# A change to a kernel

A Trainium2 kernel in raw Bass. Each change is traced through the code before it is run; then its result is given, and at the end why.

## The inputs

From the reference program:

~~~python
D_MODEL = 1024
BATCH = 1
SEQ = 512
DEPTH = 2
DEC_BATCH = 8
DEC_SEQ = 8
PAST_LEN = 512
PAGE_SIZE = 128
N_A_LAYERS = DEPTH // 2
N_B_LAYERS = DEPTH - N_A_LAYERS
HGRN_EXPAND = 128
H_A = D_MODEL // HGRN_EXPAND
DK_A = HGRN_EXPAND
DV_A = D_MODEL // H_A
CHUNK_A = 64
H_B = 16
HD_B = D_MODEL // H_B
Q_BLOCK = 128
D_FF = 4 * D_MODEL
EPS = 1e-6
SB_BIAS_INIT = -6.0
kernel_name = 'yoco_hgrn2_stickbreaking_decoder_step'
_drawn_inputs = setup_inputs
def setup_inputs(seed: int = 0) -> dict:
    key = jax.random.key(seed)
    ks = jax.random.split(key, 24)
    f32 = jnp.float32
    n_pages = PAST_LEN // PAGE_SIZE
    n_used = DEC_BATCH * n_pages
    n_pool = n_used + max(n_used // 4, 1)
    nrm = jax.random.normal
    page_table = jax.random.permutation(ks[0], n_pool)[:n_used].reshape(DEC_BATCH, n_pages).astype(jnp.int32)
    return {
        'x_prompt': nrm(ks[1], (BATCH, SEQ, D_MODEL), f32),
        'x_sample': nrm(ks[2], (DEC_BATCH, DEC_SEQ, D_MODEL), f32),
        'state_hgrn': 0.5 * nrm(ks[3], (N_A_LAYERS, DEC_BATCH, H_A, DK_A, DV_A), f32),
        'cache_k': nrm(ks[4], (n_pool, PAGE_SIZE, H_B, HD_B), f32),
        'cache_v': nrm(ks[5], (n_pool, PAGE_SIZE, H_B, HD_B), f32),
        'page_table': page_table,
        'lb_logits': 0.5 * nrm(ks[6], (N_A_LAYERS + 1, D_MODEL), f32),
        'w_in_a': nrm(ks[7], (N_A_LAYERS, D_MODEL, 4 * D_MODEL), f32) * D_MODEL ** -0.5,
        'g_onorm_a': 1.0 + 0.02 * nrm(ks[8], (N_A_LAYERS, D_MODEL), f32),
        'w_out_a': nrm(ks[9], (N_A_LAYERS, D_MODEL, D_MODEL), f32) * D_MODEL ** -0.5,
        'w_kv': nrm(ks[10], (D_MODEL, 2 * D_MODEL), f32) * D_MODEL ** -0.5,
        'g_kv': 1.0 + 0.02 * nrm(ks[11], (D_MODEL,), f32),
        'w_q_b': nrm(ks[12], (N_B_LAYERS, D_MODEL, D_MODEL), f32) * D_MODEL ** -0.5,
        'w_out_b': nrm(ks[13], (N_B_LAYERS, D_MODEL, D_MODEL), f32) * D_MODEL ** -0.5,
        'sb_bias': SB_BIAS_INIT + 0.1 * nrm(ks[19], (N_B_LAYERS, H_B), f32),
        'w_up': nrm(ks[14], (DEPTH, D_MODEL, D_FF), f32) * D_MODEL ** -0.5,
        'w_down': nrm(ks[15], (DEPTH, D_FF, D_MODEL), f32) * D_FF ** -0.5,
        'g_mix': 1.0 + 0.02 * nrm(ks[16], (DEPTH, D_MODEL), f32),
        'g_mlp': 1.0 + 0.02 * nrm(ks[17], (DEPTH, D_MODEL), f32),
        'g_final': 1.0 + 0.02 * nrm(ks[18], (D_MODEL,), f32),
    }
def setup_inputs(seed=0):
    import zlib
    import numpy as np
    out = dict(_drawn_inputs(seed))
    spreads = {}
    factors = {'g_onorm_a': 15.601,
     'g_kv': 21.85,
     'sb_bias': 64.0,
     'g_final': 24.414,
     'g_mlp': 4.853,
     'w_q_b': 8.0,
     'w_out_b': 8.0}
    for name, (base, spread) in spreads.items():
        noise = np.random.default_rng([zlib.crc32(name.encode()), seed]).standard_normal(out[name].shape)
        drawn = base * np.exp(spread * noise) if base else spread * noise
        out[name] = __import__('jax').numpy.asarray(drawn.astype(out[name].dtype))
    for name, factor in factors.items():
        out[name] = (out[name] * factor).astype(out[name].dtype)
    return out
~~~

## The kernel

This version passes the check below. Parts that the changes do not touch are left out, as marked.

~~~python
from contextlib import ExitStack
import concourse.bass as bass
from concourse import mybir
from concourse.alu_op_type import AluOpType as ALU
ACT = mybir.ActivationFunctionType
F32 = mybir.dt.float32
F32R = mybir.dt.float32r
U32 = mybir.dt.uint32
I32 = mybir.dt.int32
P = 128
DM = 1024
NB = DM // P
SEQ = 512
NSEQ = 8
NEW = 8
SMP = NSEQ * NEW
T = SEQ + SMP
HALF = T // 2
CH = 128
NCH = SEQ // CH
H_B = 16
HD = DM // H_B
NPAIR = H_B // 2
# ... lines 24 to 39 left out
    def __init__(self, sem, base=0, i=0, per=0):
        self.sem, self.base, self.i, self.per, self.k = sem, base, i, per, 0
# ... lines 42 to 49 left out
def yoco_step(nc, x_prompt, x_sample, state_hgrn, cache_k, cache_v, page_table, lb_logits, w_in_a,
# ... lines 51 to 53 left out
    with ctx:
# ... lines 55 to 71 left out
        ident = sb("ident", [P, P])
# ... lines 73 to 92 left out
        hT = sb("hT", [P, NB, T])
        wraw0, whi0, wlo0 = sb("wraw0", [P, 8, 256]), sb("whi0", [P, 8, 256], F32R), sb("wlo0", [P, 8, 256], F32R)
# ... lines 95 to 101 left out
        xb_hi = sb("xb_hi", [P, NB, T], F32R)
        xb_lo = sb("xb_lo", [P, NB, T], F32R)
# ... lines 104 to 134 left out
        (uh1, Am1, KT, zbS, tlS, RS, pastO, newE, newO, QB, Oc, kvn, zbN, tlN, qnew, bias_neg) = arena(
            xa_at, [("uh1", [P, 1280], F32R), ("Am1", [P, 1280], F32), ("KT", [P, NPAIR, 2, P], F32),
                    ("zbS", [P, 512], F32), ("tlS", [P, 512], F32), ("RS", [P, 512], F32), ("pastO", [P, NPAIR, SMP], F32),
                    ("newE", [P, NPAIR, SMP], F32), ("newO", [P, NPAIR, SMP], F32), ("QB", [P, NPAIR, 4 * NEW], F32),
                    ("Oc", [P, P], F32), ("kvn", [P, 2, P], F32), ("zbN", [SMP, 2, SMP], F32),
                    ("tlN", [P, 2, SMP], F32), ("qnew", [P, 2, SMP], F32), ("bias_neg", [P, 2, P], F32)])
# ... lines 141 to 150 left out
        acc = [ps(f"acc{s}", [P, 2, 512]) for s in range(2)]
        pL = ps("pL", [P, 2, 512])
# ... lines 153 to 155 left out
        TB, ZB = acc[1][:, 0, :], acc[1][:, 1, :]
# ... lines 157 to 161 left out
        def sem(name):
            return ctx.enter_context(nc.semaphore(name))
        raw_landed = [sem(f"raw_landed{s}") for s in range(2)]
        hi_done = sem("hi_done")
        lo_done = sem("lo_done")
        unit_done = sem("unit_done")
        acc_free = [sem(f"acc_free{a}") for a in range(2)]
# ... lines 169 to 207 left out
        kv_hi, kv_lo, kv_done, kv_free, kv_stored = (sem(n) for n in ("kv_hi", "kv_lo", "kv_done", "kv_free", "kv_stored"))
        B_full, R_full, N_free, AV_full, AV_free = (sem(n) for n in ("B_full", "R_full", "N_free", "AV_full", "AV_free"))
        B_free = [sem(f"B_free{b}") for b in range(2)]
        k_hi, q_hi, q_new, kq_lo, soft, sp_done, u_hi, u_lo, la_done, a_done = (sem(n) for n in (
            "k_hi", "q_hi", "q_new", "kq_lo", "soft", "sp_done", "u_hi", "u_lo", "la_done", "a_done"))
        n_dve, n_act, n_pe = sem("n_dve"), sem("n_act"), sem("n_pe")
        row_chain, qb_zero, QB_ready = sem("row_chain"), sem("qb_zero"), sem("QB_ready")
        kp_landed = [sem(f"kp_landed{n}") for n in range(2)]
        vp_landed = sem("vp_landed")
# ... lines 217 to 223 stand in the diff
        U_Q = U_MLP0 + 2 * FCH * NB
        U_OB = U_Q + NB
        U_MLP1 = U_OB + NB
        U_END = U_MLP1 + 2 * FCH * NB
        X_F, X_N0, X_HG, X_N1 = 0, 2 * NB, 3 * NB, 4 * NB
        X_HID0 = 5 * NB
        X_Q = X_HID0 + FCH * NB
        X_KV = X_Q + NB
        X_OB = X_KV + NB
        X_N3 = X_OB + NB
        X_HID1 = X_N3 + NB
        n_norm = {"mlp0": 0, "mix1": 1, "mlp1": 2, "final": 3}
        n_app = {"first": 0, "mix0": 2, "mlp0": 3, "q": 4, "kv": 5, "mlp1": 6}
# ... lines 237 to 246 left out
        def accv(a):
            return acc[a][:, :, 0:HALF]
# ... lines 249 to 254 left out
        def _(sp):
            def panel(s, Pn, halves, first=False):
                if not first:
                    sp.wait_ge(lo_done, Pn - 1)
                for dst, src in halves:
                    sp.dma_start(dst, src).then_inc(raw_landed[s], 16)
# ... lines 261 to 313 left out
            def kv_store(j):
                sp.wait_ge(B_free[0], 4 * j + 1)
                sp.dma_start(k_out[:, :, bass.ds(j * P, P)], kr[:]).then_inc(kv_stored, 16)
                sp.wait_ge(B_free[1], 4 * j + 1)
                sp.dma_start(v_out[:, :, bass.ds(j * P, P)], vr[:]).then_inc(kv_stored, 16)
                sp.wait_ge(N_free, j + 1)
                sp.dma_start(k_sample.rearrange("s n h d -> (s n) (h d)")[:, bass.ds(j * P, P)], kvn[0:SMP, 0, :]
                             ).then_inc(kv_stored, 16)
                sp.dma_start(v_sample.rearrange("s n h d -> (s n) (h d)")[:, bass.ds(j * P, P)], kvn[0:SMP, 1, :]
                             ).then_inc(kv_stored, 16)
            def ob_weights(a):
                wait(sp, kv_lo, 2 * NPAIR + a - 1)
                if a:
                    sp.wait_ge(raw_landed[0], 8 * U_OB + 16)
# ... lines 328 to 339 left out
            sp.wait_ge(lo_done, U_OB // 2 - 1)
# ... lines 341 to 344 left out
            sp.wait_ge(lo_done, U_OB // 2)
# ... lines 346 to 351 left out
            sp.wait_ge(unit_done, U_OB)
# ... lines 353 to 379 left out
            sp.wait_ge(kv_stored, 64 * NPAIR)
            sp.wait_ge(state_stored, 32 * NB)
        @block.gpsimd
        def _(pool):
            chain = Count(pool_chain)
            def link(ins):
                pool.wait_ge(pool_chain, chain.inc(ins))
# ... lines 387 to 402 left out
            def split_low_panel(s, Pn):
                pool.wait_ge(hi_done, Pn)
                for k in range(0, 8, 2):
                    ins = pool.tensor_tensor(wlo[s][:, k:k + 2, :], wraw[s][:, k:k + 2, :],
# ... lines 407 to 445 left out
            def split_low_unit(a):
                cols = slice(a * P, (a + 1) * P)
                for k in range(0, 8, 4):
                    ins = pool.tensor_tensor(wlo0[:, k:k + 4, cols], wraw0[:, k:k + 4, cols],
# ... lines 450 to 478 left out
        def _(act):
# ... lines 480 to 702 left out
            def mlp(Ub, Hb, Xh):
                def hidden(c):
                    with act.Fori(0, 2) as i:
                        for s in range(2):
                            for a in range(2):
                                n = Hb + NB * c + 4 * i + 2 * s + a
                                act.wait_ge(acc_free[a], Ub // 2 + 8 * c + 2 * i + s + 2)
# ... lines 710 to 723 left out
            def kv_blocks(m0, m1):
                for m in range(m0, m1):
                    act.wait_ge(unit_done, U_Q)
                    act.activation(xb_hi[:, m, :], hT[:, m, :], ACT.Copy, scale=gT[:, GKV + m:GKV + m + 1]).then_inc(n_hi, 1)
# ... lines 728 to 737 left out
            def kv_split(j, a):
# ... lines 739 to 741 left out
                act.activation(whi0[:, :, cols], wraw0[:, :, cols], ACT.Copy).then_inc(kv_hi, 1)
            def ob_split(a):
                cols = slice(a * P, (a + 1) * P)
                act.wait_ge(raw_landed[0], 8 * U_OB + 16 * a + 16)
                act.wait_ge(kv_done, 2 * NPAIR + a - 1)
                act.activation(whi0[:, :, cols], wraw0[:, :, cols], ACT.Copy).then_inc(hi_done if a else kv_hi, 1)
            def ob_high(m):
                act.wait_ge(AV_free, m + 1)
                act.activation(xb_hi[:, m, 0:SEQ], attn_o[:, m, 0:SEQ], ACT.Copy).then_inc(ao_hi, 1)
# ... lines 751 to 774 left out
            def new_factor(j):
                act.wait_ge(n_dve, 6 * j + 5)
                for hh in range(2):
                    rows = slice(64 * hh, 64 * hh + 64)
                    act.activation(newE[rows, bass.ds(j, 1), :].rearrange("p a t -> p (a t)"),
                                   ZB[rows, P + SMP * hh:P + SMP * hh + SMP], ACT.Exp, scale=-1.0).then_inc(n_act, 1)
            def new_weights(j):
                act.wait_ge(n_dve, 6 * j + 5)
                act.activation(AN[0:SMP], zbN[:], ACT.Exp).then_inc(n_act, 1)
            def softplus(j, n):
                g, hh = divmod(n, 2)
                act.wait_ge(B_free[hh], 4 * j + 2 + g)
                wait(act, u_lo, 6 * j + n - 3)
                soft3(Am[hh][:, GCOL[g]:GCOL[g] + GW[g]], tl[n % 4][:, 0:GW[g]], 18 * j + 3 * n, soft)
            def u_high(j, n):
                g, hh = divmod(n, 2)
                act.wait_ge(sp_done, 6 * j + n + 1)
                wait(act, R_full, 7 * j)
                act.activation(uh[hh][:, GCOL[g]:GCOL[g] + GW[g]], tl[n % 4][:, 0:GW[g]], ACT.Copy).then_inc(u_hi, 1)
            def weights(j, n):
                g, hh = divmod(n, 2)
                Av = Am[hh][:, GCOL[g]:GCOL[g] + GW[g]]
                act.wait_ge(la_done, 6 * j + n + 1)
                act.activation(Av, Av, ACT.Exp).then_inc(a_done, 1)
# ... lines 799 to 805 left out
            def pair(j, weights_in):
# ... lines 807 to 811 left out
                softplus(j, 2)
                new_factor(j)
                u_high(j, 0)
                new_weights(j)
                softplus(j, 3)
                u_high(j, 1)
                u_high(j, 2)
                weights_in(0)
                u_high(j, 3)
                t_copy(j + 1, 4)
                softplus(j, 4)
                t_copy(j + 1, 6)
                softplus(j, 5)
                past_soft(j + 1)
                u_high(j, 4)
                weights(j, 0)
                weights(j, 1)
                weights(j, 2)
                u_high(j, 5)
                k_high(j + 1)
                past_weights(j + 1)
                weights(j, 3)
                weights(j, 4)
                weights_in(1)
                q_new_rows(j + 1)
                weights(j, 5)
# ... lines 838 to 865 stand in the diff
                act.activation(xb_hi[:, :, SEQ:T], attn_o[:, :, SEQ:T], ACT.Copy).then_inc(os_hi, 1)
                ob_high(NB - 1)
            act.wait_ge(unit_done, U_OB - 2)
            for a in range(2):
                kv_split(0, a)
            t_copy(0, 0)
            t_copy(0, 2)
# ... lines 873 to 882 left out
            with act.Fori(1, NPAIR - 2) as j:
                pair(j, lambda a: kv_split(j + 2, a))
            pair(NPAIR - 2, ob_split)
            last_pair(NPAIR - 1)
            act.wait_ge(kv_stored, 64 * NPAIR)
            last_and_norm(U_OB // 2, U_OB, n_norm["mlp1"], n_app["mlp1"], GMLP1)
            mlp(U_MLP1, FCH * NB, X_HID1)
            def last_blocks(m0, m1):
                call, ready = n_norm["final"], h_block(U_END - NB)
                for m in range(m0, m1):
                    ready(m)
                    act.activation(nrm[:, m, :], hT[:, m, :], ACT.Square).then_inc(n_sq, 1)
# ... lines 895 to 897 left out
            def half_square(side, m):
                act.wait_ge(half_added, 2 * side + m - MB + 1)
                act.activation(nrm[:, m, Y_SIDE[side]], hT[:, m, Y_SIDE[side]], ACT.Square).then_inc(half_sq, 1)
# ... lines 901 to 938 left out
        def _(dve):
# ... lines 940 to 944 left out
            dve.memset(eps_t[:], EPS).then_inc(acc_free[0], 1)
            dve.memset(x_ss[:], 1.0).then_inc(dve_const, 1)
            dve.memset(Amat[:], 0.0).then_inc(acc_free[1], 1)
# ... lines 948 to 951 left out
            dve.tensor_copy(hT[:, :, SEQ:T], pM[:].rearrange("p (m t) -> p m t", t=SMP)).then_inc(xT_read, 1)
# ... lines 953 to 968 left out
            def first_low(hf, m0, m1):
                cols = slice(*F_COLS[hf])
                for m in range(m0, m1):
                    dve.wait_ge(n_hi, NB * hf + m + 1)
# ... lines 973 to 994 left out
            for q in range(2):
                ks = slice(4 * q, 4 * q + 4)
                dve.tensor_tensor(wlo0[:, ks, P:2 * P], wraw0[:, ks, P:2 * P], whi0[:, ks, P:2 * P].bitcast(F32), ALU.subtract
                                  ).then_inc(first_lo if q == 0 else lo_done, 1)
            def panel_low(s, Pn):
                dve.wait_ge(hi_done, Pn)
                dve.tensor_tensor(wlo[s][:], wraw[s][:], whi[s][:].bitcast(F32), ALU.subtract).then_inc(lo_done, 1)
            dve.wait_ge(x_rs_done, 2)
            for c in range(NCH + 1):
                dve.tensor_scalar(diag[:, c, :], ident[:], x_rs[:, c:c + 1], None, ALU.mult).then_inc(diag_done, 1)
# ... lines 1005 to 1009 left out
            def lower_bounds():
                dve.wait_ge(lbs_act, 1)
                dve.tensor_tensor(small[:, 0:NB], small[:, 2 * NB:3 * NB], small[:, 3 * NB:4 * NB], ALU.add).then_inc(lbs, 1)
# ... lines 1013 to 1019 left out
            def add_square(call, m):
# ... lines 1021 to 1023 left out
                dve.tensor_tensor(nrm[:, 0, :], nrm[:, 0, :], nrm[:, m, :], ALU.add).then_inc(n_tot, 1)
            def first_gate(dst, a, n, unit):
                dve.wait_ge(unit_done, unit)
                if unit == 1:
                    for hf, (c0, c1) in enumerate(F_COLS):
                        last = dve.tensor_tensor(dst[:, c0:c1], acc[a][:, hf, 0:c1 - c0], rstd[:, c0:c1], ALU.mult)
                    last.then_inc(acc_free[a], 1)
                else:
                    dve.tensor_tensor(t2v(dst), accv(a), t2v(rstd), ALU.mult).then_inc(acc_free[a], 1)
                dve.wait_ge(acc_free[a], (unit - 1) // 2 + 2)
# ... lines 1034 to 1108 left out
            def states(p):
                dve.wait_ge(lev_up, 21 * p + 21)
                dve.wait_ge(L_full, 14 * p + 11)
                for n in range(NCH):
# ... lines 1113 to 1117 left out
                    ins = dve.scalar_tensor_tensor(out=S[:, n, :], in0=S[:, n - 1, :], scalar=tot[-1][:, n:n + 1], in1=kv,
                                                   op0=ALU.mult, op1=ALU.add)
                    ins.then_inc(s_chain if n < NCH - 1 else L_free[0], 1)
            def sample_states(p):
                dve.wait_ge(sn_scaled, p + 1)
                for n in range(2):
                    dve.wait_ge(L_full, 14 * p + 12 + n)
                    dve.tensor_tensor(Sn[:, 4 * n:4 * n + 4, :], Sn[:, 4 * n:4 * n + 4, :],
                                      pL[:, 1 - n, :].rearrange("p (s v) -> p s v", v=P), ALU.add).then_inc(L_free[1 - n], 1)
# ... lines 1127 to 1137 left out
            def out_partial(m):
                hv = hT[:, m, :].rearrange(tok2, a=2)
                dve.wait_ge(part_full, m + 1)
                dve.tensor_tensor(hv, hv, accv(m), ALU.add).then_inc(part_added, 1)
            def last_head_out():
# ... lines 1143 to 1148 left out
                dve.tensor_tensor(oh[:, 0:HALF], t2[:, 0:HALF], rstd[:, 0:HALF], ALU.mult).then_inc(tail_out, 1)
# ... lines 1150 to 1156 left out
                dve.tensor_tensor(oh[:, HALF:T], t2[:, HALF:T], rstd[:, HALF:T], ALU.mult).then_inc(tail_out, 1)
# ... lines 1158 to 1240 left out
            dve.tensor_copy(rstd[:, 0:SEQ], pL[:, 0, :]).then_inc(rs0_read, 1)
            dve.tensor_copy(rstd[:, SEQ:T], pL[:, 1, 0:SMP]).then_inc(rs0_read, 1)
# ... lines 1243 to 1267 left out
            def add_to_h(Ub):
                with dve.Fori(0, 4) as i:
                    for a in range(2):
                        hv = hT[:, bass.ds(2 * i + a, 1), :].rearrange("p o (a b) -> p (o a) b", a=2)
                        dve.wait_ge(unit_done, Ub + 2 * i + a + 1)
                        dve.tensor_tensor(hv, hv, accv(a), ALU.add).then_inc(acc_free[a], 1)
            def add_to_h_last(Ub, call, app=None, g=None):
                for m in range(NB):
                    hv = hT[:, m, :].rearrange(tok2, a=2)
# ... lines 1277 to 1295 stand in the diff
                        scaled_low(app, g, m - 1, xa_hi, xa_lo)
                    if m > 1:
                        add_square(call, m - 1)
                if g is not None:
                    scaled_low(app, g, NB - 1, xa_hi, xa_lo)
                add_square(call, NB - 1)
            add_to_h_last(U_OUT, n_norm["mlp0"], n_app["mlp0"], GMLP0)
            def mlp(Ub, Hb, call, hid_hi_t, hid_lo_t, next_norm, next_app=None, next_g=None):
                def hidden(c):
                    with dve.Fori(0, 4) as i:
                        for a in range(2):
                            n = Hb + NB * c + 2 * i + a
                            hb = bass.ds(2 * i + a, 1)
                            dve.wait_ge(unit_done, Ub + 16 * c + 2 * i + a + 1)
                            dve.wait_ge(sqr_done, n + 1)
                            dve.scalar_tensor_tensor(out=t2v(relu_t[a]), in0=accv(a), scalar=0.0, in1=t2v(rstd), op0=ALU.max,
                                                     op1=ALU.mult).then_inc(acc_free[a], 1)
# ... lines 1313 to 1315 left out
                with dve.Fori(0, FCH - 1) as c:
                    hidden(c)
                    add_to_h(Ub + 16 * c + 8)
# ... lines 1319 to 1324 left out
            dve.tensor_reduce(row_bias[:], bias_m[:], mybir.AxisListType.X, ALU.add).then_inc(row_chain, 1)
# ... lines 1326 to 1331 left out
            for m in range(NB):
                dve.wait_ge(unit_done, U_Q + m + 1)
                dve.tensor_tensor(qT[:, m, :].rearrange(tok2, a=2), accv(m % 2), t2v(rstd), ALU.mult).then_inc(acc_free[m % 2], 1)
# ... lines 1335 to 1350 left out
            def kv_copy(j, a):
# ... lines 1352 to 1356 left out
                dve.tensor_tensor((kf, vf)[a][:, 0:T].rearrange(tok2, a=2), accv(0), t2v(rstd), ALU.mult).then_inc(kv_free, 1)
# ... lines 1358 to 1365 left out
            def k_rows(j):
                wait(dve, kv_stored, 64 * j)
                dve.wait_ge(B_full, 8 * j + 1)
                dve.tensor_copy(kr[:], pL[:, 0, :].rearrange("p (c f) -> p c f", f=P)).then_inc(B_free[0], 1)
            def v_rows(j):
                wait(dve, AV_full, j)
                dve.wait_ge(B_full, 8 * j + 2)
                dve.tensor_copy(vr[:], pL[:, 1, :].rearrange("p (c f) -> p c f", f=P)).then_inc(B_free[1], 1)
            def new_rows(j):
                dve.wait_ge(R_full, 7 * j + 1)
                wait(dve, n_pe, 2 * j)
                dve.tensor_copy(kvn[0:SMP], pM[0:SMP, 0:2 * P].rearrange("p (n f) -> p n f", f=P)).then_inc(N_free, 1)
            def new_logits(j):
                dve.wait_ge(R_full, 7 * j + 1)
                wait(dve, n_pe, 2 * j)
                dve.scalar_tensor_tensor(out=zbN[:], in0=pM[0:SMP, 2 * P:3 * P].rearrange("p (h t) -> p h t", t=SMP),
                                         scalar=SCALE, in1=neg_s[:].rearrange("p (a t) -> p a t", a=1).to_broadcast(
                                             [SMP, 2, SMP]), op0=ALU.mult, op1=ALU.add).then_inc(n_dve, 1)
                dve.wait_ge(n_dve, 6 * j + 1)
                for hh in range(2):
                    ins = dve.tensor_scalar(zbN[:, hh, :], zbN[:, hh, :], bias_h[0:SMP, bass.ds(2 * j + hh, 1)], None, ALU.add)
                    ins.then_inc(n_dve, 1)
            def new_sp(j):
                dve.wait_ge(n_dve, 6 * j + 3)
                dve.wait_ge(n_act, 6 * j + 3)
                dve.scalar_tensor_tensor(out=tlN[0:SMP], in0=zbN[:], scalar=0.0, in1=tlN[0:SMP], op0=ALU.max, op1=ALU.add
                                         ).then_inc(n_dve, 1)
            def new_sub(j):
                dve.wait_ge(n_pe, 2 * j + 1)
                dve.tensor_tensor(zbN[:], zbN[:], ZB[0:SMP, 0:P].rearrange("p (h t) -> p h t", t=SMP), ALU.subtract
                                  ).then_inc(n_dve, 1)
            def new_out(j):
                dve.wait_ge(n_pe, 2 * j + 2)
                for hh in range(2):
                    rows = slice(64 * hh, 64 * hh + 64)
                    ins = dve.tensor_copy(newO[rows, bass.ds(j, 1), :].rearrange("p a t -> p (a t)"),
                                          ZB[rows, 2 * P + SMP * hh:2 * P + SMP * hh + SMP])
                ins.then_inc(n_dve, 1)
            def logits_in(j, n):
                g, hh = divmod(n, 2)
                dve.wait_ge(B_full, 8 * j + n + 3)
                wait(dve, AV_full, j)
                if g == 0:
                    dve.wait_ge(bias_ready, j + 1)
                nd = len(GROUPS[g])
                c0, c1, c2 = GCOL[g], GCOL[g] + nd * P, GCOL[g] + GW[g]
                dve.scalar_tensor_tensor(out=Am[hh][:, c0:c1].rearrange("p (b t) -> p b t", t=P),
                                         in0=pL[:, hh, 0:nd * P].rearrange("p (b t) -> p b t", t=P), scalar=SCALE,
                                         in1=bias_neg[:, hh:hh + 1, :].to_broadcast([P, nd, P]), op0=ALU.mult, op1=ALU.add)
                dve.tensor_scalar(Am[hh][:, c1:c2], pL[:, hh, nd * P:GW[g]], SCALE, bias_h[:, bass.ds(2 * j + hh, 1)],
                                  ALU.mult, ALU.add).then_inc(B_free[hh], 1)
            def sp_add(j, n):
                g, hh = divmod(n, 2)
                tv = tl[n % 4][:, 0:GW[g]]
                dve.wait_ge(soft, 18 * j + 3 * n + 3)
                dve.wait_ge(B_free[hh], 4 * j + 2 + g)
                dve.scalar_tensor_tensor(out=tv, in0=Am[hh][:, GCOL[g]:GCOL[g] + GW[g]], scalar=0.0, in1=tv, op0=ALU.max,
                                         op1=ALU.add).then_inc(sp_done, 1)
            def u_low(j, n):
                g, hh = divmod(n, 2)
                cols = slice(GCOL[g], GCOL[g] + GW[g])
                dve.wait_ge(u_hi, 6 * j + n + 1)
                dve.wait_ge(sp_done, 6 * j + n + 1)
                dve.tensor_tensor(ul[hh][:, cols], tl[n % 4][:, 0:GW[g]], uh[hh][:, cols].bitcast(F32), ALU.subtract
                                  ).then_inc(u_lo, 1)
            def minus_later(j, n):
                g, hh = divmod(n, 2)
                Av = Am[hh][:, GCOL[g]:GCOL[g] + GW[g]]
                dve.wait_ge(R_full, 7 * j + n + 2)
                dve.tensor_tensor(Av, Av, pM[:, 0:GW[g]], ALU.subtract).then_inc(la_done, 1)
# ... lines 1436 to 1440 left out
            def past_logits(s):
                dve.wait_ge(zS_full, 2 * s + 2)
                wait(dve, zS_act, 4 * s)
                dve.tensor_scalar(zbS[:], ZB, SCALE, row_bias[:, 0:1], ALU.mult, ALU.add).then_inc(zS_dve, 1)
# ... lines 1445 to 1449 left out
            def past_later(s):
                wait(dve, O_full, s)
                dve.wait_ge(zS_dve, 4 * s + 2)
                dve.tensor_tensor_scan(RS[:, ::-1], ones[:, 0:1].to_broadcast([P, 512]), tlS[:, ::-1],
                                       0.0, ALU.mult, ALU.add).then_inc(zS_dve, 1)
                dve.wait_ge(zS_dve, 4 * s + 3)
                dve.tensor_tensor(zbS[:], zbS[:], RS[:], ALU.subtract).then_inc(zS_dve, 1)
            def past_AT(s):
                dve.wait_ge(AT_full, s + 1)
                dve.tensor_copy(AT[:], TB).then_inc(AT_done, 1)
            def past_out_even(s):
                dve.wait_ge(O_full, s + 1)
                wait(dve, fin_full, s)
                dve.tensor_scalar(Oc[:], ZB[:, 0:P], even_odd[:, 0:1], None, ALU.mult).then_inc(O_dve, 1)
            def past_out_odd(s):
                dve.wait_ge(O_full, s + 1)
                dve.wait_ge(O_dve, 2 * s + 1)
                dve.scalar_tensor_tensor(out=Oc[:], in0=ZB[:, P:2 * P], scalar=even_odd[:, 1:2], in1=Oc[:], op0=ALU.mult,
                                         op1=ALU.add).then_inc(O_dve, 1)
            def past_store(s):
                dve.wait_ge(fin_full, s + 1)
                for hh in range(2):
                    rows = slice(64 * hh, 64 * hh + 64)
                    dve.tensor_copy(pastO[rows, :, bass.ds(NEW * s, NEW)],
                                    ZB[rows, 2 * P:3 * P].rearrange("p (j c) -> p j c", c=2 * NEW)[:, :, hh * NEW:(hh + 1) * NEW]
                                    ).then_inc(fin_free, 1)
            def attn_out(j):
                dve.wait_ge(AV_full, j + 1)
                dve.wait_ge(kq_lo, 2 * j + 2)
# ... lines 1479 to 1484 stand in the diff
                v_rows(j)
                new_rows(j)
                if first:
                    k_low(0)
                    q_low(0)
                    past_out_even(0)
                new_logits(j)
                if first:
                    past_out_odd(0)
                logits_in(j, 0)
                t_copy(j + 1, 1)
                logits_in(j, 1)
                past_store(j)
                new_sp(j)
                logits_in(j, 2)
                sp_add(j, 0)
                new_sub(j)
                queries(j + 1)
                t_copy(j + 1, 3)
                logits_in(j, 3)
                sp_add(j, 1)
                sp_add(j, 2)
                u_low(j, 0)
                new_out(j)
                kv_copy(j + 1, 0)
                sp_add(j, 3)
                u_low(j, 1)
                logits_in(j, 4)
                minus_later(j, 0)
                t_copy(j + 1, 5)
                logits_in(j, 5)
                t_copy(j + 1, 7)
                minus_later(j, 1)
                u_low(j, 2)
                past_logits(j + 1)
                u_low(j, 3)
                sp_add(j, 4)
                minus_later(j, 2)
                sp_add(j, 5)
                past_sp(j + 1)
                u_low(j, 4)
                minus_later(j, 3)
                past_later(j + 1)
                u_low(j, 5)
                minus_later(j, 4)
                past_AT(j + 1)
                k_low(j + 1)
                minus_later(j, 5)
                kv_copy(j + 1, 1)
# ... lines 1534 to 1587 stand in the diff
                dve.wait_ge(os_hi, 1)
                dve.tensor_tensor(xb_lo[:, :, SEQ:T], attn_o[:, :, SEQ:T], xb_hi[:, :, SEQ:T].bitcast(F32), ALU.subtract
# ... lines 1590 to 1595 stand in the diff
            dve.memset(kf[:, T:SEQ + P], 0.0)
            dve.memset(kvn[SMP:P], 0.0)
            dve.memset(tlN[SMP:P], 0.0)
            t_copy(0, 3)
            dve.wait_ge(qb_zero, 1)
            queries(0)
            t_copy(0, 5)
            t_copy(0, 7)
# ... lines 1604 to 1610 left out
            with dve.Fori(1, NPAIR - 1) as j:
                pair(j, False)
            last_pair(NPAIR - 1)
            add_to_h_last(U_OB, n_norm["mlp1"], n_app["mlp1"], GMLP1)
            mlp(U_MLP1, FCH * NB, n_norm["mlp1"], xb_hi, xb_lo, None)
            def rows_out(m):
                dve.wait_ge(yT_full, m + 1)
                dve.tensor_copy(y_rows[:, 0:NCH, m * P:(m + 1) * P], pL[:, m % 2, :].rearrange("p (c f) -> p c f", f=P))
                dve.tensor_copy(y_rows[:, NCH, m * P:(m + 1) * P], (pM, pO)[m % 2][:, 0:P]).then_inc(yT_read, 1)
            for m in range(MB):
# ... lines 1621 to 1625 left out
                dve.wait_ge(unit_done, U_END - NB + m + 1)
                dve.tensor_tensor(hv, hv, accv(m % 2), ALU.add).then_inc(acc_free[m % 2], 1)
            def half_add(side, m):
                cols = Y_SIDE[side]
                dve.wait_ge(half_done, 2 * side + m - MB + 1)
                dve.tensor_tensor(hT[:, m, cols], hT[:, m, cols], acc[m % 2][:, side, 0:HALF], ALU.add).then_inc(half_added, 1)
# ... lines 1632 to 1647 left out
            dve.tensor_tensor(nrm[:, 0, 2 * P:T], nrm[:, 0, 2 * P:T], nrm[:, MB, 2 * P:T], ALU.add).then_inc(n_tot, 1)
# ... lines 1649 to 1659 left out
        def _(pe):
            def unit(s, a, Pn, x_hi, x_lo, Xb):
                unit_part(s, a, Pn, x_hi, x_lo, Xb, 0, 8)
            def unit_part(s, a, Pn, x_hi, x_lo, Xb, k0, k1):
                if k0 == 0:
                    pe.wait_ge(acc_free[a], Pn + 1)
# ... lines 1666 to 1672 left out
                if k1 == 8:
                    last.then_inc(unit_done, 1)
            def panel(s, Pn, x_hi, x_lo, Xb):
                pe.wait_ge(lo_done, Pn + 1)
                for a in range(2):
                    unit(s, a, Pn, x_hi, x_lo, Xb)
# ... lines 1679 to 1703 left out
            def first_half(hf, k0, k1):
                c0, c1 = F_COLS[hf]
                for k in range(k0, k1):
                    pe.wait_ge(x_ready, NB * hf + k + 1)
# ... lines 1708 to 1711 left out
                if (hf, k1) == (1, 8):
                    last.then_inc(unit_done, 1)
            pe.wait_ge(acc_free[0], 1)
# ... lines 1715 to 1731 left out
            def values_T(p):
                bank_free(0, p)
                pe.wait_ge(acc_free[0], 2 * p + 3)
# ... lines 1735 to 1858 left out
            def out_slice(m, k, halves, first, last, ready):
                s, a = divmod(m, 2)
                pe.wait_ge(x_ready, ready)
                for n, (w, x) in enumerate(((whi, xb_hi), (whi, xb_lo), (wlo, xb_hi))):
                    for hf, dst in halves:
                        ins = pe.matmul(dst, w[s][:, k, a * P:(a + 1) * P], x[:, k, hf * HALF:(hf + 1) * HALF],
                                        start=(first and n == 0), stop=(last and n == 2))
                return ins
# ... lines 1867 to 1872 left out
            def out_fill(n0, n1):
                for n in range(n0, n1):
# ... lines 1875 to 1884 left out
                    ins = out_slice(m, k, acc_halves(m % 2), k == 0, k == (NB - 1 if m > 1 else NB - 2), X_HG + k + 1)
# ... lines 1886 to 1942 left out
            def keys_transposed(j):
                wait(pe, B_free[0], 4 * j)
# ... lines 1945 to 1948 left out
            def values_transposed(j):
                wait(pe, B_free[1], 4 * j)
                wait(pe, la_done, 6 * j)
                pe.wait_ge(q_new, 2 * j + 2)
                pe.wait_ge(kv_free, 2 * j + 2)
                for c in range(NCH):
                    last = pe.transpose(pL[:, 1, c * P:(c + 1) * P], vf[:, c * P:(c + 1) * P], ident[:])
                last.then_inc(B_full, 1)
# ... lines 1957 to 1961 left out
            def logits(j, g):
                for hh in range(2):
                    pe.wait_ge(B_free[hh], 4 * j + 1 + g)
                if g == 0:
                    pe.wait_ge(kq_lo, 2 * j + 2)
                for kb, c0 in GROUPS[g]:
                    w = SEQ - kb * P
                    for m, (k, q) in enumerate(((khi, qhi), (khi, qlo), (klo, qhi))):
                        for hh in range(2):
                            rows = slice(64 * hh, 64 * hh + 64)
                            last = pe.matmul(pL[:, hh, c0:c0 + w], k[rows, kb * P:(kb + 1) * P], q[rows, kb * P:SEQ],
                                             start=(m == 0), stop=(m == 2))
                            if kb == GROUPS[g][-1][0] and m == 2:
                                last.then_inc(B_full, 1)
            def later_sums(j, n):
                g, hh = divmod(n, 2)
                wait(pe, la_done, 6 * j + n)
                if n == 0:
                    pe.wait_ge(N_free, j + 1)
                    pe.wait_ge(n_dve, 6 * j + 1)
                pe.wait_ge(u_lo, 6 * j + n + 1)
                for kb, c0 in GROUPS[g]:
                    for k2 in range(kb, NCH):
                        w = SEQ - k2 * P
                        c = c0 + (k2 - kb) * P
                        for u in (uh[hh], ul[hh]):
                            last = pe.matmul(pM[:, c:c + w], (tri_r if k2 == kb else ones_r)[:],
                                             u[:, UOFF[k2]:UOFF[k2] + w], start=(k2 == kb and u is uh[hh]),
                                             stop=(k2 == NCH - 1 and u is ul[hh]))
                last.then_inc(R_full, 1)
            def weighted(j):
                wait(pe, AV_free, j)
                pe.wait_ge(a_done, 6 * j + 6)
                pe.wait_ge(B_free[1], 4 * j + 1)
# ... lines 1996 to 2002 left out
            def new_sums(j):
                pe.wait_ge(fin_free, 2 * j + 2)
                pe.wait_ge(n_dve, 6 * j + 4)
                tn = tlN[:].rearrange("p h t -> p (h t)")
                pe.matmul(ZB[:, 0:P], tri_r[:].bitcast(F32), tn, start=True, stop=True)
                pe.matmul(ZB[:, P:2 * P], ones[:], tn, start=True, stop=True).then_inc(n_pe, 1)
            def new_values(j):
                pe.wait_ge(n_act, 6 * j + 6)
                pe.wait_ge(N_free, j + 1)
                pe.matmul(ZB[:, 2 * P:3 * P], kvn[:, 1, :], AN[:].rearrange("p h t -> p (h t)"), start=True, stop=True
                          ).then_inc(n_pe, 1)
# ... lines 2014 to 2055 left out
            def past_finish(s):
                pe.wait_ge(O_dve, 2 * s + 2)
                pe.transpose(ZB[:, 2 * P:3 * P], Oc[:], ident[:]).then_inc(fin_full, 1)
            def pair(j, first):
# ... lines 2060 to 2085 left out
                later_sums(j, 0)
# ... lines 2087 to 2090 left out
                later_sums(j, 1)
                past_logits(j + 1, 1)
                later_sums(j, 2)
                fill(9, 12)
                later_sums(j, 3)
                fill(12, 15)
                later_sums(j, 4)
                fill(15, 16)
                past_transposed(j + 1)
                later_sums(j, 5)
                past_values(j + 1)
                weighted(j)
            def ob_prompt_part(u, k):
                pe.wait_ge(x_ready, X_OB + k + 1)
                if k == 0:
                    pe.wait_ge(*((lo_done, U_OB // 2 + 1) if u else (kv_lo, 2 * NPAIR + 1)))
                    pe.wait_ge(kv_free, 2 * NPAIR)
                for n, (w, x) in enumerate(((whi0, xb_hi), (whi0, xb_lo), (wlo0, xb_hi))):
                    last = pe.matmul(acc[0][:, u, :], w[:, k, u * P:(u + 1) * P], x[:, k, 0:SEQ], start=(k == 0 and n == 0),
# ... lines 2110 to 2158 stand in the diff
            t_fill(0, 0)
            t_fill(0, 1)
            kv_fill(0, 2, 3)
            t_fill(0, 2)
            t_fill(0, 3)
            kv_fill(0, 3, 6)
            past_logits(0, 0)
            t_fill(0, 4)
            t_fill(0, 5)
            kv_fill(0, 6, 7)
            t_fill(0, 6)
            t_fill(0, 7)
            kv_fill(0, 7, 8)
            past_logits(0, 1)
            kv_fill(0, 8, 16)
            past_transposed(0)
            pair(0, True)
# ... lines 2176 to 2182 stand in the diff
                pe.wait_ge(hg_done, m + 1)
                wait(pe, yT_read, m - 1)
                for c, (t0, t1) in enumerate(TOK):
                    out = pL[:, m % 2, c * P:(c + 1) * P] if c < NCH else (pM, pO)[m % 2][:, 0:P]
                    last = pe.transpose(out, hg[:, m % 2, t0:t1], ident[:])
                last.then_inc(yT_full, 1)
            def half_unit(side, m, Pn, X0, k0, k1):
                for k in range(k0, k1):
                    pe.wait_ge(x_ready, X0 + k + 1)
                    for n, (w, x) in enumerate(((whi, xb_hi), (whi, xb_lo), (wlo, xb_hi))):
                        last = pe.matmul(acc[m % 2][:, side, 0:HALF], w[1][:, k, m % 2 * P:(m % 2 + 1) * P],
# ... lines 2194 to 2196 left out
            def half_rows(side, m):
# ... lines 2198 to 2203 left out
                for c in range(*Y_TOK[side]):
                    t0, t1 = TOK[c]
                    last = pe.transpose(Y_BANK[c][:, (m - MB) * P:(m - MB + 1) * P], hg[:, m % 2, t0:t1], ident[:])
# ... lines 2207 to 2220 left out
            def last_down(P0, X0):
                for m in range(MB):
                    s, a = m // 2 % 2, m % 2
                    if a == 0:
                        pe.wait_ge(lo_done, P0 + m // 2 + 1)
# ... lines 2226 to 2230 left out
                pe.wait_ge(lo_done, Pn + 1)
                pe.wait_ge(acc_free[0], Pn + 1)
                half_unit(0, MB, Pn, X0, 0, 8)
                pe.wait_ge(acc_free[1], Pn + 1)
# ... lines 2235 to 2269 left out
~~~

## The check

Each version is built for the chip and then run in the instruction-level simulator with its race detector on. The run must end, and the outputs must be finite and agree with the reference within bounds. A version can fail by a data race, a semaphore race, a deadlock, NaN or inf, wrong values, a read of memory that it has not written, or a refusal by the build. The simulator fills memory that was never written with NaN and refuses most reads of bytes that still belong to an earlier tile. The race detector takes semaphore waits and drains, with what follows from them, as order. Queue order serves between TensorE's matmuls and transposes, except in the row-tile case below; on another engine it does not order a compute instruction's write after an earlier compute instruction's read, whatever the distance. It also counts as data races, when nothing orders them, two engines on one PSUM bank and 32-partition quadrant, reads included; two matmuls from different row tiles of one tiling mode into one bank and quadrant; and two Pool instructions in which different Q7 cores both read or both write the same 16 partitions, the cores being counted from each operand's start partition. A wait on an engine's compute instruction covers its earlier compute instructions. Most reads of SBUF or PSUM bytes last written under another tensor's name are refused, padding included.

## Change 1, to the kernel above

~~~diff
--- before.py
+++ after.py
@@ -217,7 +217,8 @@
         T_full, Ta_free, Td_free = sem("T_full"), sem("Ta_free"), sem("Td_free")
         zS_full, zS_dve, zS_act, AT_full, AT_done, O_full, O_dve, fin_full, fin_free = (sem(n) for n in (
             "zS_full", "zS_dve", "zS_act", "AT_full", "AT_done", "O_full", "O_dve", "fin_full", "fin_free"))
-        os_sum, os_lo, os_hi, ob_prompt = sem("os_sum"), sem("os_lo"), sem("os_hi"), sem("ob_prompt")
+        os_sum, os_lo, os_hi, ob_prompt, os_full, os_rows = (sem(n) for n in ("os_sum", "os_lo", "os_hi", "ob_prompt",
+                                                                              "os_full", "os_rows"))
         ao_hi = sem("ao_hi")
         block = ctx.enter_context(nc.Block())
         U_IN, U_OUT, U_MLP0 = 0, 4 * NB, 5 * NB
@@ -838,28 +839,29 @@
                 q_high(j + 1)
             def last_pair(j):
                 act.wait_ge(kv_done, 2 * NPAIR)
-                for m in range(NB - 1):
+                for m in range(NB - 2):
                     ob_high(m)
                 new_soft(j)
                 softplus(j, 0)
                 softplus(j, 1)
+                u_high(j, 0)
                 softplus(j, 2)
-                u_high(j, 0)
                 u_high(j, 1)
-                new_factor(j)
                 softplus(j, 3)
+                softplus(j, 4)
                 u_high(j, 2)
-                softplus(j, 4)
-                new_weights(j)
                 u_high(j, 3)
                 softplus(j, 5)
+                weights(j, 0)
                 u_high(j, 4)
-                weights(j, 0)
+                new_factor(j)
+                new_weights(j)
+                u_high(j, 5)
                 weights(j, 1)
-                u_high(j, 5)
+                ob_high(NB - 2)
                 weights(j, 2)
+                weights(j, 3)
                 wsplit(1, U_OB // 2 + 1, U_OB // 4 + 1)
-                weights(j, 3)
                 weights(j, 4)
                 weights(j, 5)
                 act.wait_ge(os_sum, 2)
@@ -1277,19 +1279,20 @@
                     if (Ub, m) == (U_OB, 0):
                         dve.wait_ge(unit_done, Ub + 1)
                         dve.tensor_tensor(hT[:, 0, 0:SEQ], hT[:, 0, 0:SEQ], acc[0][:, 0, :], ALU.add)
-                        dve.tensor_tensor(hT[:, 0, SEQ:T], hT[:, 0, SEQ:T], TB[:, 0:SMP], ALU.add)
                     elif (Ub, m) == (U_OB, 1):
                         dve.wait_ge(ob_prompt, 1)
-                        dve.tensor_tensor(hT[:, 1, 0:SEQ], hT[:, 1, 0:SEQ], acc[0][:, 1, :], ALU.add).then_inc(acc_free[0], 1)
+                        dve.tensor_tensor(hT[:, 1, 0:SEQ], hT[:, 1, 0:SEQ], acc[0][:, 1, :], ALU.add)
                         dve.wait_ge(unit_done, Ub + 2)
-                        dve.tensor_tensor(hT[:, 1, SEQ:T], hT[:, 1, SEQ:T], ZB[:, 0:SMP], ALU.add).then_inc(acc_free[1], 1)
+                        for u in range(2):
+                            dve.tensor_tensor(hT[:, u, SEQ:T], hT[:, u, SEQ:T], ZB[:, u * P:u * P + SMP], ALU.add
+                                              ).then_inc(acc_free[u], 1)
                     elif (Ub, m) == (U_OUT, 1):
                         dve.wait_ge(unit_done, Ub + 2)
                         dve.tensor_tensor(hT[:, 1, 0:HALF], hT[:, 1, 0:HALF], pO[:, 0:HALF], ALU.add)
                         dve.tensor_tensor(hT[:, 1, HALF:T], hT[:, 1, HALF:T], pM[:, 0:HALF], ALU.add).then_inc(acc_free[1], 1)
                         panel_low(0, U_OUT // 2 + 2)
                     else:
-                        res = pL[:, :, 0:HALF] if (Ub, m) == (U_OUT, 0) else accv(m % 2)
+                        res = pL[:, :, 0:HALF] if (Ub, m) in ((U_OUT, 0), (U_OB, 2)) else accv(m % 2)
                         dve.wait_ge(unit_done, Ub + m + 1)
                         dve.tensor_tensor(hv, hv, res, ALU.add).then_inc(acc_free[m % 2], 1)
                     if m and g is not None:
@@ -1479,6 +1482,8 @@
                 dve.wait_ge(q_hi, j + 1)
                 dve.tensor_copy(attn_o[:, bass.ds(j, 1), 0:SEQ].rearrange("p a t -> p (a t)"), pO[:]).then_inc(AV_free, 1)
             def pair(j, first):
+                if not first:
+                    attn_out(j - 1)
                 k_rows(j)
                 if first:
                     past_AT(0)
@@ -1534,54 +1539,54 @@
                 past_out_even(j + 1)
                 past_out_odd(j + 1)
                 q_low(j + 1)
-                attn_out(j)
             def ob_low(m):
                 dve.wait_ge(ao_hi, m + 1)
                 dve.tensor_tensor(xb_lo[:, m, 0:SEQ], attn_o[:, m, 0:SEQ], xb_hi[:, m, 0:SEQ].bitcast(F32), ALU.subtract
                                   ).then_inc(x_ready, 1)
             def last_pair(j):
+                ob_low(0)
+                ob_low(1)
                 k_rows(j)
                 v_rows(j)
                 new_rows(j)
                 new_logits(j)
-                past_store(j)
                 logits_in(j, 0)
                 logits_in(j, 1)
-                ob_low(0)
-                ob_low(1)
+                ob_low(2)
+                new_sp(j)
+                ob_low(3)
+                sp_add(j, 0)
                 logits_in(j, 2)
-                sp_add(j, 0)
-                new_sp(j)
                 logits_in(j, 3)
-                ob_low(2)
-                new_sub(j)
                 sp_add(j, 1)
-                ob_low(3)
+                attn_out(j - 1)
+                past_store(j)
                 logits_in(j, 4)
                 u_low(j, 0)
+                u_low(j, 1)
+                logits_in(j, 5)
+                minus_later(j, 0)
                 sp_add(j, 2)
-                logits_in(j, 5)
-                u_low(j, 1)
-                minus_later(j, 0)
                 sp_add(j, 3)
                 ob_low(4)
+                minus_later(j, 1)
                 u_low(j, 2)
+                u_low(j, 3)
                 sp_add(j, 4)
-                minus_later(j, 1)
-                ob_low(5)
-                u_low(j, 3)
+                new_sub(j)
                 minus_later(j, 2)
                 sp_add(j, 5)
                 u_low(j, 4)
                 minus_later(j, 3)
+                u_low(j, 5)
+                ob_low(5)
+                new_out(j)
+                minus_later(j, 4)
+                ob_low(6)
                 dve.wait_ge(fin_free, 2 * NSEQ)
                 dve.wait_ge(n_act, 6 * NPAIR - 1)
                 dve.tensor_tensor(pastO[:], pastO[:], newE[:], ALU.mult).then_inc(os_sum, 1)
-                u_low(j, 5)
-                minus_later(j, 4)
-                ob_low(6)
                 minus_later(j, 5)
-                new_out(j)
                 dve.wait_ge(os_sum, 1)
                 dve.wait_ge(n_dve, 6 * NPAIR)
                 dve.tensor_tensor(attn_o[:, :, SEQ:T], pastO[:], newO[:], ALU.add).then_inc(os_sum, 1)
@@ -1590,6 +1595,9 @@
                                   ).then_inc(os_lo, 1)
                 attn_out(j)
                 ob_low(7)
+                dve.wait_ge(kv_stored, 64 * NPAIR)
+                dve.wait_ge(os_full, 1)
+                dve.tensor_copy(kvn[0:SMP].rearrange("p n f -> p (n f)"), TB[0:SMP, 0:2 * P]).then_inc(os_rows, 1)
             t_copy(0, 1)
             dve.memset(QB[:], 0.0).then_inc(qb_zero, 1)
             dve.memset(qnew[:], 0.0).then_inc(qb_zero, 1)
@@ -2110,49 +2118,53 @@
                                      stop=(k == 7 and n == 2))
                 if k == 7:
                     last.then_inc(ob_prompt if u else unit_done, 1)
-            def ob_sample_part(u):
+            def ob_samples():
                 pe.wait_ge(os_lo, 1)
                 for k in range(NB):
-                    for n, (w, x) in enumerate(((whi0, xb_hi), (whi0, xb_lo), (wlo0, xb_hi))):
-                        last = pe.matmul((TB, ZB)[u][:, 0:SMP], w[:, k, u * P:(u + 1) * P], x[:, k, SEQ:T],
-                                         start=(k == 0 and n == 0), stop=(k == 7 and n == 2))
-                if u:
-                    last.then_inc(unit_done, 1)
+                    for n, (x, w) in enumerate(((xb_hi, whi0), (xb_lo, whi0), (xb_hi, wlo0))):
+                        last = pe.matmul(TB[0:SMP, 0:2 * P], x[:, k, SEQ:T], w[:, k, :], start=(k == 0 and n == 0),
+                                         stop=(k == 7 and n == 2))
+                last.then_inc(os_full, 1)
+            def ob_samples_back():
+                pe.wait_ge(os_rows, 1)
+                for u in range(2):
+                    last = pe.transpose(ZB[:, u * P:(u + 1) * P], kvn[:, u, :], ident[:])
+                last.then_inc(unit_done, 1)
             def last_pair(j):
                 keys_transposed(j)
+                values_transposed(j)
                 past_finish(j)
-                values_transposed(j)
                 new_rows(j)
+                ob_prompt_part(0, 0)
                 logits(j, 0)
+                ob_prompt_part(1, 0)
+                ob_prompt_part(0, 1)
                 logits(j, 1)
-                ob_prompt_part(0, 0)
-                ob_prompt_part(1, 0)
-                new_sums(j)
-                logits(j, 2)
-                ob_prompt_part(0, 1)
                 ob_prompt_part(1, 1)
                 ob_prompt_part(0, 2)
-                later_sums(j, 0)
+                logits(j, 2)
                 ob_prompt_part(1, 2)
                 ob_prompt_part(0, 3)
+                later_sums(j, 0)
+                new_sums(j)
+                later_sums(j, 1)
                 ob_prompt_part(1, 3)
-                later_sums(j, 1)
-                new_values(j)
                 ob_prompt_part(0, 4)
                 later_sums(j, 2)
                 ob_prompt_part(1, 4)
                 later_sums(j, 3)
+                new_values(j)
+                later_sums(j, 4)
                 ob_prompt_part(0, 5)
-                later_sums(j, 4)
+                later_sums(j, 5)
                 ob_prompt_part(1, 5)
-                later_sums(j, 5)
                 ob_prompt_part(0, 6)
                 ob_prompt_part(1, 6)
                 weighted(j)
-                ob_sample_part(0)
+                ob_samples()
                 ob_prompt_part(0, 7)
                 ob_prompt_part(1, 7)
-                ob_sample_part(1)
+                ob_samples_back()
             pe.wait_ge(acc_free[0], U_OB // 2 + 1)
             kv_fill(0, 0, 2)
             pe.wait_ge(acc_free[1], U_OB // 2 + 1)
@@ -2176,7 +2188,13 @@
             with pe.Fori(1, NPAIR - 1) as j:
                 pair(j, False)
             last_pair(NPAIR - 1)
-            panel(1, U_OB // 2 + 1, xb_hi, xb_lo, X_OB)
+            pe.wait_ge(lo_done, U_OB // 2 + 2)
+            for hh in range(2):
+                pe.wait_ge(B_free[hh], 4 * NPAIR)
+            for k in range(NB):
+                ins = out_slice(2, k, [(hf, pL[:, hf, 0:HALF]) for hf in range(2)], k == 0, k == NB - 1, X_OB + k + 1)
+            ins.then_inc(unit_done, 1)
+            unit(1, 1, U_OB // 2 + 1, xb_hi, xb_lo, X_OB)
             for s in range(2):
                 panel(s, U_OB // 2 + 2 + s, xb_hi, xb_lo, X_OB)
             def rows_transposed(m):
~~~

### Trace

1. Hunks, in diff order.
 - Semaphores `os_full` and `os_rows` are added.
 - ACT `last_pair`: six `ob_high` calls first, `ob_high(NB - 2)` moved after `weights(j, 1)`, the rest reordered.
 - DVE `add_to_h_last`: the sample columns of blocks 0 and 1 come from ZB after `unit_done` Ub+2. Block 2 of U_OB comes from `pL[:, :, 0:HALF]`.
 - DVE `pair`: `attn_out(j - 1)` at the top instead of `attn_out(j)` at the end.
 - DVE `last_pair`: reordered, with a final copy of TB into `kvn`.
 - PE: `ob_samples` writes TB[0:64, 0:256], `ob_samples_back` transposes `kvn` into ZB, and `last_pair` is reordered.
 - PE tail: unit 2 goes to pL behind `B_free` waits, then `unit(1, 1, ...)` follows.

2. `attn_out` trips. Pair 0 has none; pairs 1 to 6 run `attn_out(0)` to `attn_out(5)`; `last_pair(7)` runs 6 and then 7. Each index occurs once, and AV_free reaches 8. Pairs 1 to 6 keep the old order. In the last pair `k_rows`, `v_rows` and `logits_in` now precede `attn_out(6)`. Does `vr` or `Am` get overwritten under weighted(6)? `wait(dve, AV_full, j)` with j=7 covers weighted(6). pO is rewritten only behind `wait(pe, AV_free, j)`, which is 7, so that use is closed.

3. Does DVE stall at its new first line, `ob_low(0)`? It needs ao_hi 1. ACT needs kv_done 16 and AV_free 1 to 6. AV_free 6 comes from `attn_out(5)` in pair 6, and kv_done 16 precedes `kv_copy(7, 1)`, which DVE has already passed. ACT asks for AV_free 7 only at `ob_high(6)`, so there is no cycle.

4. Last pair, j=7, first part.
 - DVE: k_rows and v_rows bring B_free to 29, so logits(7,0) can run. Its part(0,0) needs X_OB+1, already given. logits_in 0 and 1 give 30, and logits(7,1) runs.
 - PE: part(0,2) needs `ob_low(2)`, which stands before any wait on logits(7,1).
 - DVE: `new_sp` needs n_act 45 from `new_soft`. sp_add(0) needs soft 129 from softplus(0), which needs B_free[0] 30.
 - DVE: logits_in 2 and 3 give 31; sp_add(1) follows; `attn_out(6)` gives AV_free 7; `past_store(7)` gives fin_free 16.
 - PE: logits(7,2) needs B_free 31, which is met. DVE logits_in(4) then gives B_free[0] 32.

5. The ACT side of the same stretch. u_high(0) needs sp_done 43 and u_high(1) needs 44. softplus(3) needs B_free[1] 31 and u_lo 42. softplus(4) needs B_free[0] 32 and u_lo 43, while u_low(0) needs u_hi 43, already issued before it. softplus(4) rewrites tl[0]; its u_lo 43 wait covers u_low(0), which itself waited for u_high(0). For softplus(0), the literal wait u_lo 39 is short of the 41 that tl[0] needs; `B_free[0]` ≥ 30 is raised by DVE after u_low(6,4), and a wait on an engine's compute instruction covers its earlier compute instructions.

6. Middle part.
 - PE part(0,3) uses `ob_low(3)`. later_sums(0) needs u_lo 43 and n_dve 43. new_sums needs fin_free 16 and n_dve 46. later_sums(1) needs la_done 43 and u_lo 44. All are earlier on DVE than any wait on their results.
 - DVE sp_add(2) and sp_add(3) need softplus 2 and 3, issued. u_low(2) needs u_high(2), which stands after softplus(4), and that is satisfied.
 - new_sub needs n_pe 15, from new_sums. ACT new_factor and new_weights need n_dve 47.
 - sp_add(5) stands after minus_later(2), which needs later_sums(2): la_done 44, u_lo 45, and part(0,4) with `ob_low(4)`. All are given.
 - u_low(5) needs u_high(5), after new_weights. ACT there has no wait later than n_dve 47 and sp_done 48, so it proceeds.

7. End part. new_values needs n_act 48. later_sums(4) needs la_done 46. part(0,5) needs `ob_low(5)`, placed before minus_later(4). new_out needs n_pe 16, met before later_sums(4). `ob_low(6)` needs ao_hi 7, hence `attn_out(6)` and weights(1), whose la_done 44 is old. minus_later(5) gives la_done 48, ACT ends with a_done 48, and weighted(7) runs. The counters n_act, n_dve, sp_done, u_hi and a_done keep their rising order.

8. ZB bank use. The Trainium skill's PSUM page makes any two engines in one bank and quadrant collide, reads included. DVE new_sub ends before ACT new_factor (n_dve 47); PE new_values waits n_act 48, after new_factor; DVE new_out waits n_pe 16. past_store precedes new_sums through fin_free. The transposes wait os_rows, later on DVE than new_out, and DVE has also waited n_act 47. The chain has no open pair.

9. `ob_samples`. The stationary operand is x[:, k, 512:576], [128, 64], and the moving one w[:, k, :], [128, 256], both F32R as before. Output TB[0:64, 0:256] is 1 KiB of one bank, K=128. The weight halves are ready: part(0,0) waited kv_lo 17 and part(1,0) waited lo_done U_OB//2+1. TB's previous reader past_AT(7) precedes os_lo on DVE. The three split products are the same, with t now on partitions.

10. `kvn` reuse. Rows 64 to 127 were zeroed by `dve.memset(kvn[SMP:P], 0.0)`, so the full transpose reads no unwritten byte. Can the new copy overwrite rows still being read? The stores are covered by `kv_stored` ≥ 512, and new_values(7) by n_pe 16. Can that kv_stored wait deadlock? kv_store(7) needs B_free 29 and N_free 8, early in the pair; the SP line that issues it is left out. The printed SP wait for U_OB units ends with the q units, so it is no obstacle. Column u·128+t of ZB then holds feature u·128+p of token t, as the new adds read it.

11. `kvn` lies in the xa arena, which `scaled_low` later refills through xa_lo. DVE raises acc_free[0] only after unit_done Ub+2, the last transpose. The ACT `ready` test of `last_and_norm` is left out. Totals of acc_free stay one each for blocks 0 and 1, and both rises now follow the sample adds. If block 0 keys on acc_free[0], as the previous placement implies, it sees complete hT and free kvn.

12. Unit counts: part(0,7) gives Ub+1, the transposes Ub+2, the pL unit Ub+3, unit(1,1) Ub+4. `out_slice(2, ...)` has s=1, a=0, the right weight columns; each half is 288 columns, 1152 B, in its own bank. The lost acc_free[0] wait guarded acc[0], which this unit no longer writes. pL is guarded by `B_free[hh]` ≥ 32, reached by logits_in 4 and 5. lo_done U_OB//2+2 is kept, and xb_lo's sample columns were covered by os_lo. unit(1,1) waits acc_free[1] U_OB//2+2, raised after both ZB reads. The next panel waits acc_free[0] U_OB//2+3, from block 2.

13. Two extra semaphores cannot be summed from the printed lines against the 256 on the core, of which some are reserved. No SBUF or PSUM grows. The riskiest new access is the DVE overwrite of `kvn`, closed by `dve.wait_ge(kv_stored, 64 * NPAIR)` with new_out's n_pe wait; its reader is closed by `pe.wait_ge(os_rows, 1)`. No fault was met, so the version should pass, with doubt left only for the omitted `h_block` and SP lines.

Verdict before the run: it passes the check (chance of passing: 87 in 100).

### Result

The version passed the check. It also gave the right result on a Trainium2 chip.

## Why change 1 passed

A near version failed with a data race:

~~~text
RaceCondition: Single-core race (core 0)
WRITE(kvn_151) without proper synchronization with prior op READ(kvn_151) that updates kv_stored to 496, but this WRITE only waited on kv_stored >= 448. The prior op is SDMA packets on HWDGE queue of SP (qSPDynamicHW) engines 0,1,2,3,4,5,6,7,8,9,10,11,12,13,14,15 (#234 on engine 0).
Prior Instruction I-1106 :  SP DMACopy wait:S[N_free]>=8 out=[dt.float32@out_6_dram_set+896:[[1024, 64], [1, 128]]] in=[dt.float32@kvn_151_set:[[256, 64], [1, 128]]] queue=qSPDynamicHW mode=Copy oob_is_err=True cce_op=AluOpType.bypass single_packet=False ant_dge_precooked=False  update:S[kv_stored]+=16
[cut]
~~~

From that version to this one:

~~~diff
--- before.py
+++ after.py
@@ -1596,4 +1596,5 @@
                 attn_out(j)
                 ob_low(7)
+                dve.wait_ge(kv_stored, 64 * NPAIR)
                 dve.wait_ge(os_full, 1)
                 dve.tensor_copy(kvn[0:SMP].rearrange("p n f -> p (n f)"), TB[0:SMP, 0:2 * P]).then_inc(os_rows, 1)
~~~

The easiest place to break is the new DVE copy from `TB[0:SMP, 0:2 * P]` into `kvn[0:SMP]`. `kv_store(7)` reads those rows by two DMAs on the SP queue, started at `sp.wait_ge(N_free, j + 1)`, that is 8. Nothing else printed in the tail of `last_pair` orders the copy after them: `os_full` comes from PE, which waits for no store. DVE's latest earlier wait on the stores is `wait(dve, kv_stored, 64 * j)` in `k_rows(7)`, 448.

The near version lacks only `dve.wait_ge(kv_stored, 64 * NPAIR)`. Its message names this pair: a kvn write that had waited for 448, against the DMA that takes `kv_stored` to 496 = 448 + 3·16. That is the third store of pair 7, `kvn[0:SMP, 0, :]`, at offset 896 = 7·128. With the line, DVE waits for 512 = 64·8, all four stores of all eight pairs.

The check counts semaphore waits, with what follows from them, as order. The Trainium skill's DMA page adds that only the full completion count shows that a DMA's data has landed.

The other old reader, `new_values(7)`, is covered by `new_out`'s wait for n_pe 16. The new reader waits with `pe.wait_ge(os_rows, 1)`, and rows 64 to 127 hold the zeros of `dve.memset(kvn[SMP:P], 0.0)`.

The trace in hindsight. The forecast was right. Step 10 decided it: it names `kv_stored` ≥ 512 as the guard of the copy into kvn, with n_pe 16 for the PE reader, and step 13 ranks that copy as the riskiest access. The recounts agree: B_free 29 to 32, u_lo 39 against 41, n_dve 43 to 47, n_act 48, fin_free 16, and 288 columns or 1152 B. Step 11's view that block 0 keys on `acc_free[0]` rests on the left-out `h_block` code and is a guess. Step 10's absence of a deadlock rests partly on left-out SP lines, and step 13 left the semaphore total open. The pass settles the build and the absence of a deadlock, and shows no race in that region.

To carry over. When a buffer that DMAs store from is reused as staging, check that the engine overwriting it waits for the full completion count of the last stores, itself or through a later signal of an engine that has, not just the previous iteration's count or a wait made by another engine alone.
